# A change to a kernel

A Trainium2 kernel in Tile. Each change is traced through the code before it is run; then its result is given, and at the end why.

## The inputs

From the reference program:

~~~python
D_MODEL = 2048
BATCH = 1
SEQ = 512
DEPTH = 1
GRID_W = 64
CTX_LEN = 256
HEAD_DIM = 128
GDN_HEADS = 8
ATTN_HEADS = 8
KV_HEADS = 2
GQA_GROUP = ATTN_HEADS // KV_HEADS
GDN_WIDTH = GDN_HEADS * HEAD_DIM
ATTN_WIDTH = ATTN_HEADS * HEAD_DIM
KV_WIDTH = KV_HEADS * HEAD_DIM
MIX_WIDTH = GDN_WIDTH + ATTN_WIDTH
IN_COLS = 3 * GDN_WIDTH + GDN_WIDTH + 4 * GDN_HEADS + ATTN_WIDTH + 2 * KV_WIDTH + ATTN_WIDTH
CONV_K = 5
CHUNK = 64
Q_BLOCK = 128
ROPE_THETA = 10000.0
ROPE_HALF = HEAD_DIM // 4
EPS = 1e-6
kernel_name = 'hymba_style_gdn_gqa_diffusion_block'
_drawn_inputs = setup_inputs
def setup_inputs(seed: int = 0) -> dict:
    key = jax.random.key(seed)
    ks = jax.random.split(key, 16)
    nrm = jax.random.normal
    dt = jnp.exp(jax.random.uniform(ks[10], (DEPTH, 2, GDN_HEADS), minval=np.log(1e-3), maxval=np.log(1e-1)))
    return {
        'x': nrm(ks[0], (BATCH, SEQ, D_MODEL), jnp.float32),
        'c': nrm(ks[1], (BATCH, D_MODEL), jnp.float32),
        'ctx': nrm(ks[2], (BATCH, CTX_LEN, D_MODEL), jnp.float32),
        'c_ctx': nrm(ks[3], (D_MODEL,), jnp.float32),
        'w_ada': nrm(ks[4], (DEPTH, D_MODEL, 3 * D_MODEL), jnp.float32) * D_MODEL ** -0.5,
        'b_ada': nrm(ks[5], (DEPTH, 3 * D_MODEL), jnp.float32) * 0.02,
        'norm_w': 1.0 + 0.02 * nrm(ks[6], (DEPTH, D_MODEL), jnp.float32),
        'w_in': nrm(ks[7], (DEPTH, D_MODEL, IN_COLS), jnp.float32) * D_MODEL ** -0.5,
        'conv_w': nrm(ks[8], (DEPTH, CONV_K, 3 * GDN_WIDTH), jnp.float32) * CONV_K ** -0.5,
        'a_log': jnp.log(jax.random.uniform(ks[9], (DEPTH, 2, GDN_HEADS), minval=1.0, maxval=16.0)),
        'dt_bias': dt + jnp.log(-jnp.expm1(-dt)),
        'gdn_norm_w': 1.0 + 0.02 * nrm(ks[11], (DEPTH, HEAD_DIM), jnp.float32),
        'q_norm_w': 1.0 + 0.02 * nrm(ks[12], (DEPTH, HEAD_DIM), jnp.float32),
        'k_norm_w': 1.0 + 0.02 * nrm(ks[13], (DEPTH, HEAD_DIM), jnp.float32),
        'w_out': nrm(ks[14], (DEPTH, MIX_WIDTH, D_MODEL), jnp.float32) * MIX_WIDTH ** -0.5,
        'final_norm_w': 1.0 + 0.02 * nrm(ks[15], (D_MODEL,), jnp.float32),
    }
def setup_inputs(seed=0):
    import zlib
    import numpy as np
    out = dict(_drawn_inputs(seed))
    spreads = {}
    factors = {'b_ada': 3.036,
     'norm_w': 6.168,
     'gdn_norm_w': 8.0,
     'q_norm_w': 8.0,
     'k_norm_w': 8.0,
     'final_norm_w': 2.754}
    for name, (base, spread) in spreads.items():
        noise = np.random.default_rng([zlib.crc32(name.encode()), seed]).standard_normal(out[name].shape)
        drawn = base * np.exp(spread * noise) if base else spread * noise
        out[name] = __import__('jax').numpy.asarray(drawn.astype(out[name].dtype))
    for name, factor in factors.items():
        out[name] = (out[name] * factor).astype(out[name].dtype)
    return out
~~~

## The kernel

This version passes the check below. Parts that the changes do not touch are left out, as marked.

~~~python
from contextlib import ExitStack
import numpy as np
import concourse.bass as bass
import concourse.tile as tile
from concourse import mybir
F32 = mybir.dt.float32
F32R = mybir.dt.float32r
AF = mybir.ActivationFunctionType
ALU = mybir.AluOpType
AX = mybir.AxisListType
PS = bass.MemoryType.PSUM
DR = bass.MemoryType.DRAM
D = 2048
KT = D // 128
CA_BUFS = 1
FS, FV, FQ, FR = 4, 3, 1, 2
GB = 4
NZA = 5
SEQ = 512
CTX = 256
NTOK = SEQ + CTX
NH = 8
EPS = 1e-6
# ... lines 24 to 26 left out
def shape_constants():
# ... lines 28 to 37 left out
    t0, t1 = blocks(le, ge), blocks(ge, le)
    eye = np.eye(128, dtype=np.float32)
    s0, s1 = t1 - eye, t0 - eye
    ones = np.ones((128, 128), np.float32)
    q = np.arange(128)[:, None] % 32
    m16 = ((q < 16) & (np.arange(32)[None, :] >= 16)).astype(np.float32)
    cmain = np.concatenate([eye, ones, m0, m1, m16], 1).astype(np.float32)
# ... lines 45 to 53 left out
    ss = np.stack([-sin, sin], 2).reshape(SEQ, 128)
# ... lines 55 to 57 left out
def build(tc, a):
    nc = tc.nc
    V, S, G, T, SY = nc.vector, nc.scalar, nc.gpsimd, nc.tensor, nc.sync
# ... lines 61 to 63 left out
    def pool(name, bufs=1, **kw):
        return es.enter_context(tc.tile_pool(name=name, bufs=bufs, **kw))
    dram = pool("dram", 1, space=DR)
    cst = pool("cst", 1)
    wp = pool("wp", 1)
    PP = pool("psl", 2, space=PS)
# ... lines 70 to 72 left out
    NG = KT // 2
# ... lines 74 to 76 left out
    hh = (hhL, hhC)
    xts, hls = {}, {}
# ... lines 79 to 82 left out
    def hl(m, k):
        return hls[m, k // 2][:, k % 2]
    def hpass(k, hi, lo):
        return (hi, [t[:, k] for t in hh]), (hi, [hl(m, k) for m in range(2)]), (lo, [t[:, k] for t in hh])
    cmain = cst.tile([128, 416], F32, name="cmain")
    SY.dma_start(cmain, a["cmain"])
    ident, ones = cmain[:, 0:128], cmain[:, 128:256]
# ... lines 90 to 94 left out
    for p_ in (0.5, -0.5):
        expo[p_] = cst.tile([128, 8], F32, name=f"expo{int(p_ * 2) + 1}")
# ... lines 97 to 102 left out
    def split(raw, nm, lo_eng=None):
        hi = wp.tile([128, 512], F32R, tag="whi", bufs=3, name=f"whi_{nm}")
        lo = wp.tile([128, 512], F32R, tag="wlo", bufs=3, name=f"wlo_{nm}")
        S.copy(hi, raw)
        (lo_eng or G).tensor_tensor(out=lo, in0=raw, in1=hi, op=ALU.subtract)
        return hi, lo
    def wpiece(src, nm, shape, lo_eng=None):
        raw = wp.tile([128, 512], F32, tag="wraw", bufs=3, name=f"wraw_{nm}")
# ... lines 111 to 120 left out
        T.matmul(out, lhsT=lh, rhs=rh, start=start, stop=False, skip_group_check=True)
        T.matmul(out, lhsT=lh, rhs=rl, start=False, stop=False, skip_group_check=True)
        T.matmul(out, lhsT=ll, rhs=rh, start=False, stop=stop, skip_group_check=True)
    def proj_tile(col, nm, pl, pc=None):
        for _ in proj_steps(col, nm, pl, pc):
            pass
    def proj_steps(col, nm, pl, pc=None):
        for kq in range(4):
# ... lines 129 to 132 left out
            def one(out, m, k, n, lw, rt):
                T.matmul(out, lhsT=lw, rhs=rt[m], start=k == 0 and n == 0, stop=k == KT - 1 and n == 2,
                         skip_group_check=True)
            if pc is not None and kq == 0:
                for out, m, n_ in ((pl, 0, SEQ), (pc, 1, CTX)):
# ... lines 138 to 141 left out
            for x in passes:
                one(pl, 0, *x)
                if pc is not None:
                    one(pc, 1, *x)
                yield SEQ if pc is None else SEQ + CTX
    es_g = ExitStack()
    PC = es_g.enter_context(tc.tile_pool(name="psc", bufs=1, space=PS))
    PG = es_g.enter_context(tc.tile_pool(name="psg", bufs=1, space=PS))
    PB = es_g.enter_context(tc.tile_pool(name="psb", bufs=1, space=PS))
    PQ = es_g.enter_context(tc.tile_pool(name="psq", bufs=1, space=PS))
    def gtile(shape, nm):
        return PG.tile(shape, F32, tag="g", name=nm)
    def btile(shape, nm):
# ... lines 155 to 165 stand in the diff
        off = n - SEQ
        if not ctx:
            raw = raw[:, CTX + 2:]
        acc = cvp.tile([128, 770], F32, tag="cacc", bufs=CA_BUFS, name=f"cacc_{nm}")
        acc = acc[:, :n]
        def w(j):
            return cvT[:, j * 24 + t:j * 24 + t + 1]
        e = raw[:, 2:]
        S.activation(acc, raw[:, 0:n], AF.Copy, scale=w(0))
        for i0, m in ((off, SEQ), (0, CTX))[:2 if ctx else 1]:
            for j in range(1, 5):
                x = acc[:, i0:i0 + m]
                V.scalar_tensor_tensor(out=x, in0=raw[:, i0 + j:i0 + j + m], scalar=w(j), in1=x,
                                       op0=ALU.mult, op1=ALU.add)
        if ctx:
# ... lines 181 to 186 stand in the diff
    def silu(eng, out, x, t):
        eng.scalar_tensor_tensor(out=out, in0=t, scalar=1.0, in1=x, op0=ALU.add, op1=ALU.mult)
    def mul(eng, out, x, y):
        eng.tensor_tensor(out=out, in0=x, in1=y, op=ALU.mult)
    es_u = ExitStack()
    up = es_u.enter_context(tc.tile_pool(name="up", bufs=1, side="right", reuse_waits="tile"))
    UUs = [up.tile([128, 12, 128], F32, name="UU0")]
    G.memset(UUs[0], 0.0)
# ... lines 195 to 202 left out
    px_ = es_x.enter_context(tc.tile_pool(name="px", bufs=1, side="right", reuse_waits="tile"))
    xraw = [px_.tile([128, 774], F32, name=f"xraw{i}") for i in range(2)]
    es0 = ExitStack()
    p0 = es0.enter_context(tc.tile_pool(name="p0", bufs=1))
    vrow = p0.tile([97, 128], F32, name="vrow")
    crow = p0.tile([120, 128], F32, name="crow")
# ... lines 209 to 211 left out
    def vec_columns():
        pv = gtile([128, 512], "pv")
        T.transpose(out=pv[:, 0:97], in_=vrow, identity=ident[:97, :97])
        T.transpose(out=pv[:, 128:248], in_=crow, identity=ident[:120, :120])
        V.tensor_copy(vT, pv[:, 0:97])
        V.tensor_scalar(out=cvT, in0=pv[:, 128:248], scalar1=0.5, scalar2=None, op0=ALU.mult)
        G.memset(cs, 0.0)
        S.activation(sg, vT[:, 64:96], AF.Tanh, scale=0.5)
        V.tensor_scalar(out=sg, in0=sg, scalar1=0.5, scalar2=0.5, op0=ALU.mult, op1=ALU.add)
        for m in range(2):
            mul(V, cs[:, :, m:m + 1], vT[:, 64 + 16 * m:80 + 16 * m].unsqueeze(2), sg[:, 16 * m:16 * m + 16].unsqueeze(2))
        V.tensor_copy(scol, cs[:, :, 0])
        V.tensor_scalar(out=b1, in0=vT[:, 16:32], scalar1=1.0, scalar2=None, op0=ALU.add)
    es_p0 = ExitStack()
    es_p0.enter_context(tc.manual_schedule(engines={mybir.EngineType.PE}))
    BIG = 6
    def big(shape, nm):
        return p0.tile(shape, F32, tag="big", bufs=BIG, name=nm)
    xss = []
    for t in range(6):
# ... lines 232 to 260 stand in the diff
            for i in range(4):
                c0 = (k + i) * 128
                T.transpose(out=tp[:, i], in_=xt_[:, c0:c0 + 128], identity=ident)
            for i in range(0, 4, 2):
                p_ = (k + i) // 2
# ... lines 266 to 277 stand in the diff
            return v[:, k0:k0 + n].unsqueeze(2).to_broadcast([128, n, 2])
        ada_ps = gtile([128, 512], f"ada{g}")
        for j in range(KT // rows):
            wt = big([128, rows, 2, 256], f"wada{g}_{j}")
            for s in range(2):
                src = w_ada[j * rows * 128:(j + 1) * rows * 128, s * D + k0 * 128:s * D + k0 * 128 + 256]
                SY.dma_start(wt[:, :, s], src.rearrange("(k p) c -> p k c", p=128))
            for r in range(rows):
# ... lines 286 to 292 stand in the diff
        yield
        tp = gtile([128, 4, 128], f"adat{g}")
        for i in range(4):
            T.transpose(out=tp[:, i], in_=part[:, i * 128:(i + 1) * 128], identity=ident)
        V.tensor_reduce(out=md.rearrange("p s i m -> p (s i) m"),
                        in_=tp.rearrange("p a (g m) -> p a m g", g=4)[:, :, 0:2], axis=AX.X, op=ALU.add)
        V.tensor_tensor(out=md[:, 0], in0=md[:, 0], in1=vec(vT), op=ALU.add)
        V.tensor_tensor(out=md[:, 1], in0=md[:, 1], in1=vec(b1), op=ALU.add)
        mul(V, md[:, 1], md[:, 1], vec(vT[:, 48:64]))
    wg = p0.tile([128, KT, 32], F32, name="wg")
    w0 = {}
    def first_weights(k):
        rows = w_in[k * 128:(k + 1) * 128]
        src = rows[:, 0:2048].rearrange("p (s c) -> p s c", s=2)[:, :, 0:256]
        hi, lo = wpiece(src, f"w0_{k}", 256)
        raw, vhi, vlo = [p0.tile([128, 128], t_, tag=i, bufs=3, name=f"{i}{k}")
                         for i, t_ in (("w0r", F32), ("w0h", F32R), ("w0l", F32R))]
        SY.dma_start(raw, rows[:, COL_V:COL_V + 128])
        S.copy(vhi, raw)
        G.tensor_tensor(out=vlo, in0=raw, in1=vhi, op=ALU.subtract)
        w0[k] = (hi[:, 0], vhi, hi[:, 1]), (lo[:, 0], vlo, lo[:, 1])
    hfs = {}
    def make_h(p_):
        md = mds[p_]
# ... lines 317 to 336 stand in the diff
                              (1, 0, vlat, cctx[:, 1]), (0, 1, qlat1, None)):
            for n, (lw, rt) in enumerate(hpass(k, hi[s], lo[s])):
                lw = lw[:, c * 128:(c + 1) * 128]
                fi, la = k == 0 and n == 0, k == KT - 1 and n == 2
                T.matmul(pl, lhsT=lw, rhs=rt[0], start=fi, stop=la, skip_group_check=True)
                if pcx is not None:
# ... lines 343 to 348 stand in the diff
    adv = p0.tile([128, 2, 8, 2, 6], F32, name="adv")
# ... lines 350 to 357 stand in the diff
            V.tensor_copy(gso[:, p_lo:p_lo + n // 2, 0], v[:, 0:n // 2])
            V.tensor_copy(gso[:, p_lo:p_lo + n // 2, 1], v[:, n // 2:n][:, ::-1])
        yield
        gtp = gtile([128, 6, 32], "gtp")
        for p in range(6):
            T.transpose(out=gtp[:, p], in_=gso[:, p].rearrange("g h t -> g (h t)"), identity=ident[:32, :32])
        S.activation(adt[:, 0], adt[:, 0], AF.Exp)
        for hf_ in range(2):
            pr = slice(64 * hf_, 64 * hf_ + 64)
            for v in range(2):
                d = v if hf_ == 0 else 1 - v
                src = gtp[pr].rearrange("t p (k d h) -> t d k h p", k=2, d=2)[:, d]
                V.tensor_copy(gx[pr, :, :, v], src)
                s2 = adt[pr].rearrange("t k (d h) -> t d k h", d=2)[:, d].unsqueeze(3).to_broadcast([64, 2, 8, 6])
                V.tensor_copy(adv[pr, :, :, v], s2)
        S.activation(gsc["beta"], flat(gx[:, 0]), AF.Tanh, scale=0.5)
        V.tensor_scalar(out=gsc["beta"], in0=gsc["beta"], scalar1=0.5, scalar2=0.5, op0=ALU.mult, op1=ALU.add)
        V.tensor_tensor(out=zg, in0=flat(gx[:, 1]), in1=flat(adv[:, 1]), op=ALU.add)
# ... lines 376 to 388 stand in the diff
        first_weights(k)
    SY.dma_start(wg, w_in[:, COL_G:COL_G + 32].rearrange("(k p) c -> p k c", p=128))
    make_h(0)
    klat = PP.tile([128, SEQ], F32, tag="pl", name="klat0")
    vlat = PP.tile([128, SEQ], F32, tag="pl", name="vlat0")
    qlat = stile([128, SEQ], "qlat0", "o")
    klat1 = stile([128, SEQ], "klat1", "k")
    qlat1 = stile([128, SEQ], "qlat1", "s")
    cctx = PC.tile([128, 2, CTX], F32, tag="pc", name="cctx0")
    cctx1 = btile([128, 2, CTX], "cctx1")
# ... lines 399 to 405 stand in the diff
            if k == 8:
                SY.dma_start(ctri, a["ctri"])
# ... lines 408 to 424 stand in the diff
    growd = dram.tile([2, 96, 64], F32, name="growd")
    def gates(h0, h1):
        n = (h1 - h0) * 12
        nm = f"_{h0}"
        cols = slice(h0 * 12, h1 * 12)
        z, u, s_, w_ = [t[:, cols] for t in (zg, ug, s_g, w_g)]
        gg = gg_[:, h0:h1]
        V.tensor_scalar(out=s_, in0=u, scalar1=2.0, scalar2=None, op0=ALU.add)
        V.reciprocal(s_, s_)
        mul(V, s_, s_, u)
        mul(V, w_, s_, s_)
        V.tensor_scalar(out=u, in0=w_, scalar1=1.0 / 17.0, scalar2=None, op0=ALU.mult)
        for d in (15, 13, 11, 9, 7, 5, 3):
            V.scalar_tensor_tensor(out=u, in0=u, scalar=1.0 / d, in1=w_, op0=ALU.add, op1=ALU.mult)
        V.scalar_tensor_tensor(out=u, in0=u, scalar=1.0, in1=s_, op0=ALU.add, op1=ALU.mult)
        V.tensor_scalar(out=u, in0=u, scalar1=2.0, scalar2=None, op0=ALU.mult)
        V.scalar_tensor_tensor(out=z, in0=z, scalar=0.0, in1=u, op0=ALU.max, op1=ALU.add)
        V.scalar_tensor_tensor(out=flat(gg), in0=z, scalar=-1.0, in1=ag[:, cols], op0=ALU.mult, op1=ALU.mult)
# ... lines 443 to 446 left out
        for v in range(2):
            for s in range(2):
                T.matmul(gcv[:, s, :, v], lhsT=tri[2 * s + v], rhs=gg[:, :, v], start=True, stop=True,
                         skip_group_check=True)
        for hf_ in range(2):
            pr = slice(64 * hf_, 64 * hf_ + 64)
# ... lines 453 to 460 left out
        V.tensor_scalar(out=gsc["negeg"][:, cols], in0=gsc["negeg"][:, cols], scalar1=-1.0, scalar2=None, op0=ALU.mult)
        yield
        gtr = gtile([n, 128], "gtr" + nm)
        T.transpose(out=gtr, in_=gsc["gcum"][:, cols], identity=ident)
# ... lines 465 to 509 left out
    def gdn_prep(h):
# ... lines 511 to 519 left out
        ss = gp.tile([128, 10], F32, tag="ss", bufs=2, name=f"ss{nm}")
        NT = gp.tile([128, 6, 64], F32, tag="NT", bufs=1, name=f"NT{nm}")
        jk = NT[:, 0:2].rearrange("p a b -> p (a b)")
        t1 = gtile([128, 4, 128], f"t1{nm}")
# ... lines 524 to 545 left out
        V.tensor_scalar(out=sk[0:64, 2:6], in0=ss[0:64, 0:4], scalar1=EPS, scalar2=None, op0=ALU.add)
        V.tensor_scalar(out=sk[64:128, 2:6], in0=ss[64:128, 4:8], scalar1=EPS, scalar2=None, op0=ALU.add)
        V.tensor_scalar(out=sk[:, 0:2], in0=ss[:, 8:10], scalar1=EPS, scalar2=None, op0=ALU.add)
        V.tensor_scalar(out=sq[64:128], in0=ss[64:128, 0:4], scalar1=EPS, scalar2=EPS * 128.0,
                        op0=ALU.add, op1=ALU.mult)
        V.tensor_scalar(out=sq[0:64], in0=ss[0:64, 4:8], scalar1=EPS, scalar2=EPS * 128.0,
                        op0=ALU.add, op1=ALU.mult)
# ... lines 553 to 555 left out
        G.tensor_tensor(out=vin, in0=sk, in1=expo[0.5][:, :6], op=ALU.pow)
        cc = gp.tile([128, 3, 12], F32, tag="cc", bufs=2, name=f"cc{nm}")
        V.tensor_tensor(out=cc[:, 0].rearrange("p (v q) -> p v q", v=2),
                        in0=gsc["beta"][:, col].rearrange("p (v q) -> p v q", v=2),
                        in1=rk2.unsqueeze(1).to_broadcast([128, 2, 6]), op=ALU.mult)
        V.tensor_scalar(out=cc[:, 1], in0=cc[:, 0], scalar1=-1.0, scalar2=None, op0=ALU.mult)
        mul(V, cc[:, 2], cc[:, 0], gsc["esuf"][:, col])
        G.tensor_tensor(out=gr, in0=gr, in1=gsc["gcum"][:, col].unsqueeze(2).to_broadcast([128, 12, 64]),
                        op=ALU.subtract)
# ... lines 565 to 577 left out
        for s in range(2):
            pr = slice(64 * s, 64 * s + 64)
# ... lines 580 to 582 left out
        V.tensor_tensor(out=gr, in0=gr, in1=cc[:, 1].unsqueeze(2).to_broadcast([128, 12, 64]), op=ALU.mult)
# ... lines 584 to 613 left out
        with tc.high_priority(offset=1500):
# ... lines 615 to 638 left out
        V.transpose(out=flat3(DT), in_=flat3(DD))
# ... lines 640 to 697 left out
    def gdn_scan(h):
# ... lines 699 to 707 left out
        steps = [(0, 0), (0, 1), (1, 1), (1, 0)] + [(0, p) for p in range(2, 6)] + [(1, p) for p in range(5, 1, -1)]
        for si, (v, p) in enumerate(steps):
# ... lines 710 to 714 left out
            halves = ((slice(0, 64), dt_), (slice(64, 128), db))
# ... lines 716 to 719 left out
            else:
                ks = kss[:, si % 2].rearrange("q (d e) -> q d e", d=2)
                r = gp2.tile([128, 128], F32, tag="r", bufs=1, name=f"r{nm}_{si}")
                if lat:
                    T.matmul(ks[:, dt_], lhsT=kq[:, p - 2], rhs=st[:, dt_], start=True, stop=True,
                             skip_group_check=True)
                    T.matmul(ks[:, db], lhsT=kq[:, 9 - p], rhs=st[:, db], start=True, stop=True,
                             skip_group_check=True)
                else:
                    T.matmul(ks, lhsT=kc[:, p].rearrange("c s t -> c (s t)"), rhs=st, start=True, stop=True,
                             skip_group_check=True)
# ... lines 731 to 738 left out
                if lat:
                    with tc.high_priority(offset=1000):
                        for (rows, _), d in zip(halves, (db, dt_)):
                            S.activation(oq[rows, v, p - 2], ks[rows, d], AF.Copy,
                                         scale=gsc["egsw"][rows, gcol:gcol + 1])
# ... lines 744 to 764 left out
            if lat:
                T.matmul(o[:, p - 2], lhsT=IB[:, v * 4 + p - 2], rhs=vn, start=v == 0 and p == 2, stop=v == 1,
                         skip_group_check=True)
# ... lines 768 to 771 left out
        G.tensor_tensor(out=oq[:, 1], in0=osb, in1=oq[:, 1], op=ALU.add)
        V.tensor_tensor(out=osb, in0=oq[:, 1], in1=o, op=ALU.add)
        for p in range(4):
            S.activation(jk, osb[:, p], AF.Square, accum_out=ms[:, p:p + 1])
        V.scalar_tensor_tensor(out=ms, in0=ms, scalar=1.0 / 128.0, in1=sq, op0=ALU.mult, op1=ALU.add)
# ... lines 777 to 786 left out
    A = {}
# ... lines 788 to 800 left out
        V.tensor_scalar(out=ss[:, :n], in0=ss[:, :n], scalar1=1.0 / 128.0, scalar2=EPS, op0=ALU.mult, op1=ALU.add)
        power(ss[:, :n], -0.5)
        V.tensor_tensor(out=out, in0=ps, in1=ss[:, :n].unsqueeze(2).to_broadcast([128, n, 128]), op=ALU.mult)
# ... lines 804 to 807 left out
        V.tensor_tensor(out=y, in0=y, in1=t2, op=ALU.add)
    def split_from(ps_ap, hi, lo):
        S.copy(hi, ps_ap)
        V.tensor_tensor(out=lo, in0=ps_ap, in1=hi, op=ALU.subtract)
# ... lines 812 to 815 left out
    def attn_prep():
# ... lines 817 to 835 left out
        def normed(tp, n, nm, tb, out):
            ss = gp.tile([128, 10], F32, tag="ss", bufs=2, name=f"ss{nm}")
# ... lines 838 to 848 left out
        for kv in range(2):
# ... lines 850 to 857 left out
            for t0, n in parts:
                yield
                tp = transposes(chs, t0, n, bank(f"vtp{kv}{t0}")[:, :n])
                split_from(tp, vah[:, t0:t0 + n, kv * 128:kv * 128 + 128], val[:, t0:t0 + n, kv * 128:kv * 128 + 128])
            chs = load(kvd[1], "kvch10", NTOK) if kv == 0 else load(qad[0], "qc0", SEQ)
            for t0, n in parts:
                yield
                src = kn[:, base + t0:base + t0 + n].rearrange("p t d -> p (t d)")
                tp = transposes(src, 0, n, bank(f"ktp{kv}{t0}")[:, :n])
                sl = slice(t0 * 128, (t0 + n) * 128)
# ... lines 868 to 873 left out
        A["qt"] = [apr.tile([128, SEQ], F32R, tag=i, bufs=2, name=f"{i}0") for i in ("qTh", "qTl")]
        split_from(tp.rearrange("p t c -> p (t c)"), *A["qt"])
    F1, F2, F3 = 3900, 2700, 3200
    PREP_AT = (0, 2, 4, 6, 8, 10, 12, 27, 29, 31, 33)
    def soon():
# ... lines 879 to 899 stand in the diff
    fed = set()
    def feed_k(h):
        pl = PP.tile([128, SEQ], F32, tag="pl", name=f"kl{h}")
        pc = PC.tile([128, CTX], F32, tag="pc", name=f"kx{h}")
        yield from proj_steps(COL_K + h * 128, f"k{h}", pl, pc)
        gdn_post_k(h, take(pl, pc))
    def feed_q(h):
        pl = PP.tile([128, SEQ], F32, tag="pl", name=f"ql{h}")
        yield from proj_steps(COL_Q + h * 128, f"q{h}", pl)
        gdn_post_q(h, take(pl, None))
    def feed_v(h):
        pl = PP.tile([128, SEQ], F32, tag="pl", name=f"vl{h}")
        pc = PC.tile([128, CTX], F32, tag="pc", name=f"vx{h}")
        yield from proj_steps(COL_V + h * 128, f"v{h}", pl, pc)
        gdn_post_v(h, take(pl, pc))
        fed.add(h)
    def feed_kva(i):
        pl = PP.tile([128, SEQ], F32, tag="pl", name=f"kvl{i}")
        pc = PC.tile([128, CTX], F32, tag="pc", name=f"kvx{i}")
# ... lines 919 to 924 left out
    def feed_out(col, nm, dst):
        pl = PP.tile([128, SEQ], F32, tag="pl", name=f"{nm[0]}al{nm[1:]}")
# ... lines 927 to 966 left out
        for _ in gen:
# ... lines 968 to 970 left out
    with first_of_all():
        next(g0, None)
    pull(22000)
    with first_of_all():
        next(g0, None)
    pull(3000)
    with first_of_all():
        next(g0, None)
    prep = gdn_prep(0)
    for i, n in enumerate((3000, 5500, 5500, 4000, 14000, 6000)):
        pull(n)
        next(prep, None)
        if i == 4:
            gdn_post_k(1, raws[3])
    gdn_post_q(1, raws[4])
    es_x.close()
    run(g1, 3000, 9000, 8000)
# ... lines 988 to 994 stand in the diff
        while (h + 1 if h + 1 < NH else "kva") not in fed:
            pull(1)
        scan = gdn_scan(h)
        if h + 1 < NH:
            prep, prep_at = gdn_prep(h + 1), PREP_AT
        else:
# ... lines 1001 to 1003 left out
            apr = es_p.enter_context(tc.tile_pool(name="apr", bufs=1, side="right", reuse_waits="tile"))
            prep, prep_at = attn_prep(), range(1, 36, 2)
        slot = 0
        for n in scan:
            if n is None:
                break
            pull(n)
            if slot in prep_at:
                next(prep, None)
            if slot == 6 and tail is not None:
                next(tail, None)
            slot += 1
        for _ in prep:
# ... lines 1017 to 1019 left out
    next(tail, None)
    for _ in feed:
# ... lines 1022 to 1025 left out
    apm = es_a2.enter_context(tc.tile_pool(name="apm", bufs=1, reuse_waits="tile"))
    mh = [apm.tile([128, SEQ], F32R, name=f"mh{i}") for i in range(1)]
    ml = [apm.tile([128, SEQ], F32R, name=f"ml{i}") for i in range(1)]
    es_M = ExitStack()
    Mp = es_M.enter_context(tc.tile_pool(name="Mp", bufs=1, reuse_waits="tile"))
    M = [Mp.tile([128, SEQ], F32, name=f"M{i}") for i in range(16)]
# ... lines 1032 to 1038 stand in the diff
    def attn_q(h):
# ... lines 1040 to 1062 stand in the diff
    def attn_qt(h, qn):
        tp = transposes(qn.rearrange("p t d -> p (t d)"), 0, 4, ttile([128, 4, 128], f"qtp2{h}"))
# ... lines 1065 to 1095 stand in the diff
        for qi in range(2):
            for jj in range(2):
                j = j2 * 2 + jj
                T.transpose(out=tp3[:, jj, qi * 128:qi * 128 + 128],
                            in_=prs[qi][:, j * 128:j * 128 + 128], identity=ident)
        pth = ap_.tile([128, 2, 256], F32R, tag="pth", bufs=3, name=f"pth{h}_{qp}_{j2}")
        ptl = ap_.tile([128, 2, 256], F32R, tag="ptl", bufs=3, name=f"ptl{h}_{qp}_{j2}")
        split_from(tp3, pth, ptl)
        return pth, ptl
    def attn_spread(h, qp, dg):
        ov = ttile([128, 256], f"ov{h}_{qp}")
        T.matmul(ov, lhsT=ones, rhs=dg.rearrange("p a b -> p (a b)"), start=True, stop=True)
        over = ap_.tile([128, 256], F32, tag="ov", bufs=2, name=f"ov{h}_{qp}")
        S.copy(over, ov)
        return over
    def attn_values(h, qp, pts, over):
        kv = h // 4
        op = PSt.tile([128, 256], F32, tag="o", name=f"o{h}_{qp}")
# ... lines 1114 to 1117 left out
        if (h, qp) in early:
# ... lines 1119 to 1126 left out
        S.activation(e, pl, AF.Tanh, scale=0.5)
# ... lines 1128 to 1131 left out
        for qp in range(2):
# ... lines 1133 to 1138 left out
    zs = list(range(8)) + list(range(8 + NZA, 16))
    def z_piece(n):
# ... lines 1141 to 1143 left out
        return wpiece(src, f"z{i}_{kq}", 128)
    def fillers():
        pieces = [z_piece(0), z_piece(1)]
        over = None
        yield
        for n in range(4 * len(zs)):
            i, kq = zs[n // 4], n % 4
            if n + 2 < 4 * len(zs):
                pieces.append(z_piece(n + 2))
            if kq == 2 and outs:
                gate_out(*outs.pop(0))
            hi, lo = pieces.pop(0)
            if kq == 0:
                pl = PP.tile([128, SEQ], F32, tag="pl", name=f"zl{i}")
            for k4 in range(4):
                k = kq * 4 + k4
# ... lines 1160 to 1170 stand in the diff
            over = i, pl
        z_over(*over)
    def gate_out(c, acc, row):
        pr = PP.tile([128, 512], F32, tag="pl", name=f"gater{c}")
# ... lines 1175 to 1181 stand in the diff
            raw = ap_.tile([128, 512], F32, tag="graw", bufs=GB, name=f"graw{i}")
            SY.dma_start(raw, w_ada[k * 128:(k + 1) * 128, 2 * D + c * 512:2 * D + c * 512 + 512])
            return raw
        def bias(c):
            row = ap_.tile([128, 512], F32, tag="ze", bufs=2, name=f"grow{c}")[0:1]
            SY.dma_start(row, a["b_ada"][:, 2 * D + c * 512:2 * D + c * 512 + 512])
            return row
        raws = [load(i) for i in range(GB - 1)]
        acc = last = None
        yield
        for i in range(4 * KT):
            c, k = divmod(i, KT)
            raw = raws.pop(0)
            if k == 0:
                last, acc = acc, ap_.tile([128, 512], F32, tag="gacc", bufs=2, name=f"gacc{c}")
            if k == 0:
                V.tensor_scalar(out=acc, in0=raw, scalar1=scol[:, k:k + 1], scalar2=None, op0=ALU.mult)
            else:
                V.scalar_tensor_tensor(out=acc, in0=raw, scalar=scol[:, k:k + 1], in1=acc, op0=ALU.mult, op1=ALU.add)
            if i + GB - 1 < 4 * KT:
                raws.append(load(i + GB - 1))
            if k == 3 and c:
                outs.append((c - 1, last, bias(c - 1)))
            yield
        outs.append((3, acc, bias(3)))
# ... lines 1207 to 1209 left out
    for i in range(NZA):
        SY.dma_start(M[8 + i], zad[i])
    rows = gate_rows()
    next(rows)
    gen = fillers()
    es_m4 = ExitStack()
# ... lines 1216 to 1224 stand in the diff
        h, qp = divmod(u, 2)
        more = h + 1 < NH
        prs, pts = None, []
# ... lines 1228 to 1248 stand in the diff
            silu(V, M[8 + u], M[8 + u], e)
            early.update(((u, 0), (u, 1)))
        fill(FQ)
        if more:
            if qp == 0:
                qns = attn_norm(h + 1, qcs.pop(h + 1))
                next(qns)
                if h + 3 < NH:
# ... lines 1257 to 1264 stand in the diff
        pass
    for o_ in outs:
        gate_out(*o_)
    es_m4.close()
    es_p0.close()
    es_p.close()
    es_h.close()
    es_m = ExitStack()
    mp = es_m.enter_context(tc.tile_pool(name="mp", bufs=1, side="right", reuse_waits="tile"))
    for i in range(16):
        if i >= 1:
            mh.append(mp.tile([128, SEQ], F32R, name=f"mh{i}"))
            ml.append(mp.tile([128, SEQ], F32R, name=f"ml{i}"))
        S.copy(mh[i], M[i])
        V.tensor_tensor(out=ml[i], in0=M[i], in1=mh[i], op=ALU.subtract)
    es_M.close()
    es_o = ExitStack()
    op_ = es_o.enter_context(tc.tile_pool(name="op", bufs=1, reuse_waits="tile"))
# ... lines 1283 to 1297 left out
        S.activation(tt, y, AF.Square, accum_out=fss[:, t, c:c + 1])
        mul(V if c == 3 else G, y, y, fwb[:, cs_])
    for c in range(4):
# ... lines 1301 to 1313 left out
        for k in range(KT):
            hi = op_.tile([128, 512], F32R, name=f"wlh{k}")
            lo = op_.tile([128, 512], F32R, name=f"wll{k}")
            raw = op_.tile([128, 512], F32, tag="rawl", bufs=2, name=f"rawl{k}")
# ... lines 1318 to 1321 left out
        for t in range(4):
# ... lines 1323 to 1328 left out
            V.tensor_reduce(out=f, in_=fss[:, t], axis=AX.X, op=ALU.add)
            V.tensor_scalar(out=f, in0=f, scalar1=1.0 / D, scalar2=EPS, op0=ALU.mult, op1=ALU.add)
            power(f, -0.5)
            for q in range(2):
                qs = slice(q * 1024, q * 1024 + 1024)
                if q == 0:
                    S.activation(yx[:, t, qs], yx[:, t, qs], AF.Copy, scale=f)
                else:
                    V.tensor_scalar(out=yx[:, t, qs], in0=yx[:, t, qs], scalar1=f, scalar2=None, op0=ALU.mult)
                SY.dma_start(a["out"][0, t * 128:t * 128 + 128, qs], yx[:, t, qs])
    es_o.close()
    es_m.close()
    es_a2.close()
    es.close()
_INS = ["x", "c", "ctx", "c_ctx", "w_ada", "b_ada", "norm_w", "w_in", "conv_w", "a_log", "dt_bias",
        "gdn_norm_w", "q_norm_w", "k_norm_w", "w_out", "final_norm_w"]
# ... lines 1345 to 1351 stand in the diff
        arr = np.ascontiguousarray(arr)
        arrays[f"in_{name}"] = arr
        aps[name] = nc.dram_tensor(f"in_{name}", arr.shape, mybir.dt.from_np(arr.dtype), kind="ExternalInput").ap()
    aps["out"] = nc.dram_tensor("out_y", (1, SEQ, D), F32, kind="ExternalOutput").ap()
    with tile.TileContext(nc) as tc:
        build(tc, aps)
    r = run_bass_kernel_spmd(nc, [arrays], core_ids=[0])
    return r.results[0]["out_y"]
~~~

## The check

Each version is built for the chip and then run in the instruction-level simulator with its race detector on. The run must end, and the outputs must be finite and agree with the reference within bounds. A version can fail by a data race, a semaphore race, a deadlock, NaN or inf, wrong values, a read of memory that it has not written, or a refusal by the build. The simulator fills memory that was never written with NaN and refuses most reads of bytes that still belong to an earlier tile. Tile gives a tile its slot at its first write; tiles of one tag take their slots in the order in which the code first writes them, while other ready work may be reordered; a deadlock over slots is found when the kernel is built.

## Change 1, to the kernel above

~~~diff
--- before.py
+++ after.py
@@ -155,11 +155,12 @@
         return PB.tile(shape, F32, tag="b", name=nm)
     def stile(shape, nm, tag):
         return PQ.tile(shape, F32, tag=tag, name=nm)
-    def take(pl, pc, raw=None):
+    def take(pl, pc, raw=None, eng=None):
         raw = next_craw() if raw is None else raw
+        copy = S.copy if eng is None else eng.tensor_copy
         if pc is not None:
-            S.copy(raw[:, 2:2 + CTX], pc)
-        S.copy(raw[:, CTX + 4:CTX + 4 + SEQ], pl)
+            copy(raw[:, 2:2 + CTX], pc)
+        copy(raw[:, CTX + 4:CTX + 4 + SEQ], pl)
         return raw
     def conv(t, nm, raw, ctx):
         n = SEQ + (CTX + 2 if ctx else 0)
@@ -181,6 +182,8 @@
             S.activation(e[:, :CTX], acc[:, :CTX], AF.Tanh)
         S.activation(e[:, off:off + SEQ], acc[:, off:], AF.Tanh)
         return acc, e, off
+    def zero(t):
+        S.activation(t, cmain[:, 0:1].to_broadcast([128, t.shape[-1]]), AF.Copy, scale=0.0)
     def power(x, p):
         n = x.shape[-1]
         G.tensor_tensor(out=x, in0=x, in1=expo[p][:, :n], op=ALU.pow)
@@ -232,29 +235,21 @@
         xt_ = big([128, D], f"xs{t}")
         SY.dma_start(xt_, a["ctx"][0, t * 128:(t + 1) * 128] if t < 2 else a["x"][0, (t - 2) * 128:(t - 1) * 128])
         xss.append(xt_)
-        if t == 1:
-            SY.dma_start(vrow[64:80], a["c"].rearrange("b (k p) -> (b k) p", p=128))
-            SY.dma_start(vrow[80:96], a["c_ctx"].rearrange("(k p) -> k p", p=128))
-            SY.dma_start(vrow[0:48], a["b_ada"].rearrange("b (k p) -> (b k) p", p=128))
-            SY.dma_start(vrow[48:64], a["norm_w"].rearrange("b (k p) -> (b k) p", p=128))
-            SY.dma_start(vrow[96:97], a["gdn_norm_w"])
-            SY.dma_start(crow, a["conv_w"][0].rearrange("j (t p) -> (j t) p", p=128))
+    SY.dma_start(vrow[64:80], a["c"].rearrange("b (k p) -> (b k) p", p=128))
+    SY.dma_start(vrow[80:96], a["c_ctx"].rearrange("(k p) -> k p", p=128))
+    SY.dma_start(vrow[0:48], a["b_ada"].rearrange("b (k p) -> (b k) p", p=128))
+    SY.dma_start(vrow[48:64], a["norm_w"].rearrange("b (k p) -> (b k) p", p=128))
+    SY.dma_start(vrow[96:97], a["gdn_norm_w"])
+    SY.dma_start(crow, a["conv_w"][0].rearrange("j (t p) -> (j t) p", p=128))
     banks = [lambda nm: stile([128, 4, 128], nm, "k"), lambda nm: stile([128, 4, 128], nm, "s"),
              lambda nm: stile([128, 4, 128], nm, "o"), lambda nm: btile([128, 4, 128], nm)]
     ssx = p0.tile([128, 6], F32, name="ssx")
-    ssh = p0.tile([128, 6, 2], F32, name="ssh")
+    rb = p0.tile([128, NTOK], F32, name="rb")
     def turn(t):
         xt_ = xss[t]
-        for q in range(2):
-            junk = p0.tile([128, D // 2], mybir.dt.bfloat16, tag="junk", bufs=1, name=f"junk{t}{q}")
-            S.activation(junk, xt_[:, q * 1024:q * 1024 + 1024], AF.Square, accum_out=ssh[:, t, q:q + 1])
-        V.tensor_tensor(out=ssx[:, t:t + 1], in0=ssh[:, t, 0:1], in1=ssh[:, t, 1:2], op=ALU.add)
-        V.tensor_scalar(out=ssx[:, t:t + 1], in0=ssx[:, t:t + 1], scalar1=1.0 / D, scalar2=EPS,
-                        op0=ALU.mult, op1=ALU.add)
-        power(ssx[:, t:t + 1], -0.5)
-        for eng, c0, c1 in ((V, 0, 1536), (G, 1536, 2048)):
-            eng.tensor_scalar(out=xt_[:, c0:c1], in0=xt_[:, c0:c1], scalar1=ssx[:, t:t + 1], scalar2=None,
-                              op0=ALU.mult)
+        junk = p0.tile([128, D], mybir.dt.bfloat16, tag="junk", bufs=1, name=f"junk{t}")
+        r = ssx[:, t:t + 1]
+        S.activation(junk, xt_, AF.Square, accum_out=r)
         m, tok = (1, t * 128) if t < 2 else (0, t * 128 - CTX)
         for k in range(0, KT, 4):
             tp = banks[k // 4](f"xt{t}_{k}")
@@ -266,12 +261,22 @@
                 if (m, p_) not in xts:
                     xts[m, p_] = low_tile(m, p_, F32, "x")
                 dst = xts[m, p_][:, :, tok:tok + 128]
-                if p_ in (2, 5, 7):
+                if p_ == 5:
                     S.copy(dst, tp[:, i:i + 2])
                 else:
                     V.tensor_copy(dst, tp[:, i:i + 2])
+        V.tensor_scalar(out=r, in0=r, scalar1=1.0 / D, scalar2=EPS, op0=ALU.mult, op1=ALU.add)
+        power(r, -0.5)
+        rd = p0.tile([128, 128], F32, tag="rd", bufs=2, name=f"rd{t}")
+        V.tensor_scalar(out=rd, in0=ident, scalar1=r, scalar2=None, op0=ALU.mult)
+        return rd
+    def spread(t, rd):
+        rp = gtile([128, 128], f"rp{t}")
+        T.matmul(rp, lhsT=ones, rhs=rd, start=True, stop=True)
+        t0 = (t + 4) % 6 * 128
+        S.copy(rb[:, t0:t0 + 128], rp)
     mds = {}
-    def ada(g):
+    def ada(g, halves=False):
         n, k0, rows = 2, 2 * g, 4
         md = mds[g] = p0.tile([128, 2, 2, 2], F32, tag="md", bufs=4, name=f"md{g}")
         def vec(v):
@@ -286,7 +291,7 @@
                 kk = j * rows + r
                 T.matmul(ada_ps[32 * r:32 * r + 32], lhsT=cs[:, kk], rhs=wt[:, r].rearrange("p s c -> p (s c)"),
                          start=kk < 4, stop=kk >= KT - 4, skip_group_check=True)
-            if j == 1:
+            if j == 1 and halves:
                 yield
         part = p0.tile([128, 512], F32, tag="part", bufs=2, name=f"part{g}")
         V.tensor_copy(part, ada_ps)
@@ -317,20 +322,25 @@
         for i in range(2):
             k = 2 * p_ + i
             hf = hfs[k] = p0.tile([128, NTOK], F32, tag="hf", bufs=3, name=f"hf{k}")
-            for m_, t0, t1 in ((0, CTX, NTOK), (1, 0, CTX)):
-                V.tensor_scalar(out=hf[:, t0:t1], in0=xts[m_, p_][:, i], scalar1=md[:, 1, i, m_:m_ + 1],
-                                scalar2=md[:, 0, i, m_:m_ + 1], op0=ALU.mult, op1=ALU.add)
-                S.copy(hh[m_][:, k], hf[:, t0:t1])
+            for m_, t0, t1 in ((0, 0, SEQ), (1, SEQ, NTOK)):
+                V.scalar_tensor_tensor(out=hf[:, t0:t1], in0=xts[m_, p_][:, i], scalar=md[:, 1, i, m_:m_ + 1],
+                                       in1=rb[:, t0:t1], op0=ALU.mult, op1=ALU.mult)
+                S.activation(hh[m_][:, k], hf[:, t0:t1], AF.Identity, bias=md[:, 0, i, m_:m_ + 1])
         for m_ in range(2):
             hls[m_, p_] = low_tile(m_, p_, F32R, "h")
-        for k in (2 * p_, 2 * p_ + 1):
-            for m_, t0, t1 in ((0, CTX, NTOK), (1, 0, CTX)):
-                V.tensor_tensor(out=hl(m_, k), in0=hfs[k][:, t0:t1], in1=hh[m_][:, k], op=ALU.subtract)
+        for i in range(2):
+            k = 2 * p_ + i
+            for m_, t0, t1 in ((0, 0, SEQ), (1, SEQ, NTOK)):
+                V.scalar_tensor_tensor(out=hl(m_, k), in0=hfs[k][:, t0:t1], scalar=md[:, 0, i, m_:m_ + 1],
+                                       in1=hh[m_][:, k], op0=ALU.add, op1=ALU.subtract)
     def gate_sums(p_):
-        for k in (2 * p_, 2 * p_ + 1):
+        for i in range(2):
+            k = 2 * p_ + i
             for j in range(3):
                 T.matmul(gps[32 * j:32 * j + 32], lhsT=wg[:, k], rhs=hfs[k][:, 256 * j:256 * j + 256],
                          start=False, stop=k == KT - 1, skip_group_check=True)
+            T.matmul(gps[96:128, 0:2], lhsT=wg[:, k], rhs=mds[p_][:, 0, i], start=False, stop=k == KT - 1,
+                     skip_group_check=True)
     def project(k):
         hi, lo = w0[k]
         for s, c, pl, pcx in ((2, 0, klat, cctx[:, 0]), (2, 1, klat1, cctx1[:, 0]), (0, 0, qlat, None),
@@ -343,6 +353,7 @@
                     T.matmul(pcx, lhsT=lw, rhs=rt[1], start=fi and s != 1, stop=la, skip_group_check=True)
             yield
     gsb = p0.tile([32, NTOK], F32, name="gsb")
+    gsh = p0.tile([32, 2], F32, name="gsh")
     gso = p0.tile([32, 6, 2, 64], F32, name="gso")
     gx = p0.tile([128, 2, 8, 2, 6], F32, name="gx")
     adt = p0.tile([128, 2, 16], F32, name="adt")
@@ -350,8 +361,11 @@
     def flat(t):
         return t.rearrange("p h v q -> p (h v q)")
     def gates_in():
+        V.tensor_copy(gsh, gps[96:128, 0:2])
         for j in range(3):
-            V.tensor_copy(gsb[:, 256 * j:256 * j + 256], gps[32 * j:32 * j + 32])
+            c0 = (j + 1) % 3 * 256
+            V.tensor_scalar(out=gsb[:, c0:c0 + 256], in0=gps[32 * j:32 * j + 32], scalar1=gsh[:, j // 2:j // 2 + 1],
+                            scalar2=None, op0=ALU.add)
         for lo_c, n in ((0, 4), (4, 8)):
             v = gsb[:, lo_c * 64:(lo_c + n) * 64].rearrange("p (c t) -> p c t", t=64)
             p_lo = 0 if n == 4 else 2
@@ -376,13 +390,17 @@
         V.tensor_copy(ag, flat(adv[:, 0]))
         V.scalar_tensor_tensor(out=ug, in0=zg, scalar=-1.0, in1=zg, op0=ALU.mult, op1=ALU.min)
         S.activation(ug, ug, AF.Exp)
+    rds = []
     for t in range(6):
-        turn(t)
+        rds.append(turn(t))
         if t == 1:
             vec_columns()
+        if t:
+            spread(t - 1, rds[t - 1])
         if t == 4:
-            first = ada(0)
+            first = ada(0, True)
             next(first)
+    spread(5, rds[5])
     next(first)
     next(first, None)
     for k in range(2):
@@ -399,7 +417,8 @@
     gps = cctx1[:, 1]
     for g in range(NG):
         slot = 0
-        ahead = ada(g + 1) if g + 1 < NG else gates_in()
+        ahead = ada(g + 1, g < 2) if g + 1 < NG else gates_in()
+        steps = (5, 9, 10) if g < 2 else (6, 8) if g == 2 else (3, 5)
         for k in (2 * g, 2 * g + 1):
             if k + 2 < KT:
                 first_weights(k + 2)
@@ -408,17 +427,20 @@
                 SY.dma_start(adt[:, 0], a["a_log"].rearrange("b d h -> b (d h)").to_broadcast([128, 16]))
                 SY.dma_start(adt[:, 1], a["dt_bias"].rearrange("b d h -> b (d h)").to_broadcast([128, 16]))
             for _ in project(k):
-                if slot == (3 if g == 0 else 0):
+                if slot == (0 if g + 1 == NG else steps[0]):
                     gate_sums(g)
                 if g + 1 < NG:
-                    if slot in (2, 4, 6):
+                    if slot in steps:
                         next(ahead, None)
-                    if slot == 6:
-                        make_h(g + 1)
+                        if slot == steps[-1]:
+                            make_h(g + 1)
                 elif slot == 1:
                     with tc.high_priority(offset=2500):
                         next(ahead)
                 slot += 1
+        if g < 2:
+            next(ahead, None)
+            make_h(g + 1)
     with tc.high_priority(offset=2500):
         next(ahead, None)
     es0.close()
@@ -879,21 +901,22 @@
         return tc.high_priority(offset=1500)
     def first_of_all():
         return tc.high_priority(offset=2500)
-    raws = [take(klat, cctx[:, 0]), take(qlat, None), take(vlat, cctx[:, 1]),
-            take(klat1, cctx1[:, 0], xraw[0]), take(qlat1, None, xraw[1])]
+    with tc.high_priority(offset=4000):
+        raws = [take(klat, cctx[:, 0]), take(qlat, None), take(vlat, cctx[:, 1], None, V),
+                take(klat1, cctx1[:, 0], xraw[0]), take(qlat1, None, xraw[1])]
     gdn_post_k(0, raws[0])
     gdn_post_q(0, raws[1])
     gdn_post_v(0, raws[2])
     gp = es_g.enter_context(tc.tile_pool(name="gp", bufs=1, reuse_waits="tile"))
     ktoks = [gp.tile([128, 6, 2, 128], F32, name=f"ktok{i}") for i in range(2)]
     for i in range(2):
-        G.memset(ktoks[i], 0.0)
+        zero(ktoks[i].rearrange("p a s d -> p (a s d)"))
     nd2s = [dram.tile([48, 32, 32], F32, name=f"nd2{i}") for i in range(2)]
     for t in nd2s:
         SY.dma_start(t, UUs[0][0:48, 0:8].rearrange("p a b -> p (a b)").rearrange("p (j i) -> p j i", i=32))
     IBs = [gp.tile([128, 8, 128], F32, name=f"IB{i}") for i in range(2)]
     for i in range(2):
-        G.memset(IBs[i], 0.0)
+        zero(IBs[i].rearrange("p a d -> p (a d)"))
     kvd = dram.tile([4, 128, NTOK], F32, name="kvd")
     qad = dram.tile([NH, 128, SEQ], F32, name="qad")
     zad = dram.tile([NZA, 128, SEQ], F32, name="zad")
@@ -988,7 +1011,7 @@
     es1.close()
     gp2 = es_g.enter_context(tc.tile_pool(name="gp2", bufs=1, reuse_waits="tile"))
     UUs.append(gp2.tile([128, 12, 128], F32, name="UU1"))
-    G.memset(UUs[1], 0.0)
+    zero(UUs[1].rearrange("p a d -> p (a d)"))
     run(prep, 5000, 30000, 5000, 7000, 6000)
     tail = None
     for h in range(NH):
@@ -1032,7 +1055,6 @@
     ap_ = es_p.enter_context(tc.tile_pool(name="ap", bufs=1, reuse_waits="tile"))
     PSs = es_p.enter_context(tc.tile_pool(name="pss", bufs=1, space=PS, reuse_waits="tile"))
     PSt = es_p.enter_context(tc.tile_pool(name="pst", bufs=1, space=PS, reuse_waits="tile"))
-    SC = 128.0 ** -0.5
     def ttile(shape, nm):
         return PSt.tile(shape, F32, tag="t", bufs=2, name=nm)
     kTh, kTl, vah, val = [A[i] for i in ("kTh", "kTl", "vah", "val")]
@@ -1040,23 +1062,23 @@
         qc = ap_.tile([128, SEQ], F32, tag="qc", bufs=2, name=f"qc{h}")
         SY.dma_start(qc, qad[h])
         return qc
+    scs = {0: ap_.tile([128, 4], F32, name="sc0")}
+    G.memset(scs[0], 128.0 ** -0.5)
     def attn_norm(h, qc):
         tp = transposes(qc, 0, 4, ttile([128, 4, 128], f"qtp{h}"))
         qn = ap_.tile([128, 4, 128], F32, tag="qn", bufs=1, name=f"qn{h}")
-        ss = ap_.tile([128, 4], F32, tag="hss", bufs=2, name=f"hss{h}")
+        ss = scs[h] = ap_.tile([128, 4], F32, tag="hss", bufs=2, name=f"hss{h}")
         jk = ap_.tile([128, 128], mybir.dt.bfloat16, tag="hjk", bufs=1, name=f"hjk{h}")
         S.copy(qn, tp)
         for t in range(4):
             S.activation(jk, qn[:, t], AF.Square, accum_out=ss[:, t:t + 1])
-        V.tensor_scalar(out=ss, in0=ss, scalar1=1.0 / 128.0, scalar2=EPS, op0=ALU.mult, op1=ALU.add)
+        V.tensor_scalar(out=ss, in0=ss, scalar1=128.0 * EPS, scalar2=None, op0=ALU.add)
         power(ss, -0.5)
-        yield qn
-        mul(V, qn, qn, ss.unsqueeze(2).to_broadcast([128, 4, 128]))
+        yield
         t2 = ap_.tile([128, 4, 128], F32, tag="rt2", bufs=1, name=f"rt2{h}")
         tb = A["tab"]
         mul(V, t2.rearrange("p t (a s r) -> p (t a) s r", a=2, s=2), swapped(qn),
             tb[:, 1].rearrange("p t (a s r) -> p (t a) s r", a=2, s=2))
-        yield qn
         mul(V, qn, qn, tb[:, 0])
         V.tensor_tensor(out=qn, in0=qn, in1=t2, op=ALU.add)
         yield qn
@@ -1065,31 +1087,32 @@
         qt = [apr.tile([128, SEQ], F32R, tag=i, bufs=2, name=f"{i}{h}") for i in ("qTh", "qTl")]
         split_from(tp.rearrange("p t c -> p (t c)"), *qt)
         return qt
-    def attn_scores(h, qp, qTh, qTl):
+    def attn_scores(h, qp, qTh, qTl, sc):
         kv = h // 4
         sp = PSs.tile([128, 2 * NTOK], F32, tag="s", name=f"s{h}_{qp}")
         sos = [sp[:, qi * NTOK:(qi + 1) * NTOK] for qi in range(2)]
-        mxs = [ap_.tile([128, 2], F32, tag="mx", bufs=4, name=f"mx{h}_{qp}_{qi}") for qi in range(2)]
         for qi in range(2):
             qsl = slice((qp * 2 + qi) * 128, (qp * 2 + qi + 1) * 128)
             for c0, c1 in (((0, 512), (512, 768)) if qi == 0 else ((0, 256), (256, 768))):
                 mm3(sos[qi][:, c0:c1], qTh[:, qsl], qTl[:, qsl], kTh[:, kv, c0:c1], kTl[:, kv, c0:c1], True, True)
-        for qi in range(2):
-            V.tensor_reduce(out=mxs[qi][:, 0:1], in_=sos[qi], axis=AX.X, op=ALU.max)
-            V.tensor_scalar(out=mxs[qi][:, 0:1], in0=mxs[qi][:, 0:1], scalar1=-SC, scalar2=None, op0=ALU.mult)
-        return sos, mxs
-    def attn_exp(h, qp, sos, mxs):
+        mx = ap_.tile([128, 2, 2], F32, tag="mx", bufs=3, name=f"mx{h}_{qp}")
+        V.tensor_reduce(out=mx[:, 0], in_=sp.rearrange("p (a c) -> p a c", a=2), axis=AX.X, op=ALU.max)
+        V.scalar_tensor_tensor(out=mx[:, 0], in0=mx[:, 0], scalar=-1.0, in1=sc[:, 2 * qp:2 * qp + 2],
+                               op0=ALU.mult, op1=ALU.mult)
+        return sos, mx
+    def attn_exp(h, qp, sos, mx, sc):
         prs = []
         for qi in range(2):
             pr = ap_.tile([128, NTOK], F32, tag="pr", bufs=4, name=f"pr{h}_{qp}_{qi}")
-            S.activation(pr, sos[qi], AF.Exp, bias=mxs[qi][:, 0:1], scale=SC, accum_out=mxs[qi][:, 1:2])
+            S.activation(pr, sos[qi], AF.Exp, bias=mx[:, 0, qi:qi + 1], scale=sc[:, 2 * qp + qi:2 * qp + qi + 1],
+                         accum_out=mx[:, 1, qi:qi + 1])
             prs.append(pr)
-        return prs, mxs
-    def attn_over(h, qp, mxs):
+        return prs
+    def attn_over(h, qp, mx):
         dg = ap_.tile([128, 2, 128], F32, tag="dg", bufs=2, name=f"dg{h}_{qp}")
-        for qi in range(2):
-            V.reciprocal(mxs[qi][:, 1:2], mxs[qi][:, 1:2])
-            V.tensor_scalar(out=dg[:, qi], in0=ident, scalar1=mxs[qi][:, 1:2], scalar2=None, op0=ALU.mult)
+        V.reciprocal(mx[:, 1], mx[:, 1])
+        V.tensor_tensor(out=dg, in0=ident.unsqueeze(1).to_broadcast([128, 2, 128]),
+                        in1=mx[:, 1].unsqueeze(2).to_broadcast([128, 2, 128]), op=ALU.mult)
         return dg
     def attn_pt(h, qp, prs, j2):
         tp3 = ttile([128, 2, 256], f"pt{h}_{qp}_{j2}")
@@ -1160,11 +1183,6 @@
                 for m, (lw, rt) in enumerate(((hi[:, k4], hhL[:, k]), (hi[:, k4], hl(0, k)), (lo[:, k4], hhL[:, k]))):
                     T.matmul(pl, lhsT=lw, rhs=rt, start=k == 0 and m == 0, stop=k == KT - 1 and m == 2,
                              skip_group_check=True)
-                if n >= 2 and k4 % 2 == 0:
-                    pace[0] += 66
-                    while pace[0] >= 8 * len(zs) - 12:
-                        pace[0] -= 8 * len(zs) - 12
-                        next(rows, None)
                 if over is not None and k == 1:
                     z_over(*over)
                 yield
@@ -1175,7 +1193,7 @@
         T.matmul(pr[0:32], lhsT=ones[:, 0:32], rhs=acc, start=True, stop=True)
         V.tensor_tensor(out=row, in0=row, in1=pr[0:1], op=ALU.add)
         SY.dma_start(grd[:, c * 512:c * 512 + 512], row)
-    outs, pace = [], [0]
+    outs = []
     def gate_rows():
         def load(i):
             c, k = divmod(i, KT)
@@ -1216,9 +1234,12 @@
     es_m4.enter_context(tc.manual_schedule(engines={mybir.EngineType.Activation, mybir.EngineType.DVE,
                                                     mybir.EngineType.Pool}))
     next(gen)
-    def fill(n):
-        for _ in range(n):
-            next(gen, None)
+    def fill(n, gates=0):
+        for i in range(max(n, gates)):
+            if i < n:
+                next(gen, None)
+            if i < gates:
+                next(rows, None)
     qt = A["qt"]
     before = None
     for u in range(2 * NH + 1):
@@ -1228,21 +1249,18 @@
         if before is not None:
             pts = [attn_pt(before[0], before[1], before[2], j2) for j2 in range(2)]
         if h < NH:
-            sos, mxs = attn_scores(h, qp, *qt)
+            sos, mx = attn_scores(h, qp, *qt, scs[h])
         if before is not None:
             pts.append(attn_pt(before[0], before[1], before[2], 2))
-            over = attn_spread(before[0], before[1], before[3])
+            over = attn_spread(before[0], before[1], dg)
         if h < NH:
-            prs, mxs = attn_exp(h, qp, sos, mxs)
-            if qp == 1 and more:
-                next(qns)
-            fill(FS + 5 * (before is None))
+            prs = attn_exp(h, qp, sos, mx, scs[h])
             if qp == 1 and more:
                 qn = next(qns)
+            fill(FS + 5 * (before is None), 2)
         if before is not None:
-            fill(FV)
+            fill(FV, 2)
             attn_values(before[0], before[1], pts, over)
-        dg = attn_over(h, qp, mxs) if h < NH else None
         if u < NZA:
             e = ap_.tile([128, SEQ], F32, tag="ze", bufs=2, name=f"zae{u}")
             S.activation(e, M[8 + u], AF.Tanh, scale=0.5)
@@ -1257,8 +1275,10 @@
                     qcs[h + 3] = attn_q(h + 3)
             else:
                 qt = attn_qt(h + 1, qn)
+        if h < NH:
+            dg = attn_over(h, qp, mx)
         fill(FR)
-        before = h, qp, prs, dg
+        before = h, qp, prs
     for _ in gen:
         pass
     for _ in rows:
@@ -1345,7 +1365,7 @@
 def kernel(**inputs):
     import concourse.bacc as bacc
     from concourse.bass_utils import run_bass_kernel_spmd
-    nc = bacc.Bacc("TRN2", target_bir_lowering=False, num_devices=1, dynamic_dma_scratch_size=2048)
+    nc = bacc.Bacc("TRN2", target_bir_lowering=False, num_devices=1, dynamic_dma_scratch_size=1024)
     arrays, aps = {}, {}
     cmain, ctri, rope = shape_constants()
     for name, arr in [(n, inputs[n]) for n in _INS] + [("cmain", cmain), ("ctri", ctri), ("rope", rope)]:
~~~

### Trace

1. The hunks, in order:
- `take` gains `eng`; `copy` is `S.copy` or `eng.tensor_copy`. Touches the raw conv buffers and the projection PSUM tiles.
- `zero(t)` is new: ScalarE Copy with scale 0.0 from `cmain[:, 0:1]`.
- The `vrow`/`crow` loads move behind the six `xs` loads.
- `ssh` goes and `rb` [128,768] comes. `turn` squares whole rows, transposes unscaled x, and returns a diagonal `rd` (bufs 2). `spread` puts `rp{t}` in a `gtile` and copies it to `rb`.
- `ada` gets `halves`, which makes its middle yield conditional.
- `make_h` applies `rb`, with latents at 0:512 and ctx at 512:768. `gate_sums` adds a matmul into `gps[96:128, 0:2]`. `gates_in` adds `gsh` and permutes columns.
- The start-up loop calls `spread(t - 1, ...)` and `ada(0, True)`; the main loop gets `steps`.
- The takes run at high priority, vlat's on V. The ktok, IB and UU1 memsets become `zero`.
- Attention: `scs` row scales, a joint `mx` tile (bufs 3), `attn_over` moved later, `fill(n, gates)` in place of `pace`.
- DMA scratch goes from 2048 to 1024.

2. `take` and `zero`. `vlat` and `cctx` are PSUM fp32, which VectorE may read, and the output is SBUF. `zero` reads `cmain[:, 0:1]`, filled by `SY.dma_start(cmain, a["cmain"])` with finite 0/1 values, so the product is 0. The view of `ktoks` has 6*2*128 = 1536 elements, matching the broadcast to `t.shape[-1]`. Both close.

3. Is `rb` in the order that `make_h` reads? `t0 = (t + 4) % 6 * 128` gives t=0: 512, t=1: 640, t=2: 0, t=3: 128, t=5: 384. The two ctx tiles land in 512:768 and the latents in 0:512, as in `((0, 0, SEQ), (1, SEQ, NTOK))`. `ones.T @ rd` puts r_j in column j of every partition. The layout closes.

4. Which slot does `rp{t}` take? `gtile` returns `PG.tile(shape, F32, tag="g", name=nm)` from the pool `psg` with `bufs=1`, so there is one slot for `pv`, every `rp`, every `ada_ps` and every `adat`.
The loop by hand:
- t=0: `turn(0)`; no spread, since `if t:` is false.
- t=1: `turn(1)`, `vec_columns()` writes `pv`, then `spread(0)` writes `rp0`. `pv` ends with the reads inside `vec_columns`, all traced before `rp0`.
- t=2, 3: `rp1`, `rp2`, each read once by `S.copy(rb[...], rp)`.
- t=4: `turn(4)`, `spread(3)` writes `rp3`, then `first = ada(0, True)` and `next(first)`.

5. What has `next(first)` left behind? `ada_ps = gtile([128, 512], "ada0")`. The loop has KT // rows = 4 trips. Trips j=0 and j=1 issue matmuls for kk = 0..7, with `start=kk < 4` and no stop. At j=1 with `halves` true the generator yields. So `ada0` has its first write and holds the only "g" slot. Still to come are the matmuls of kk = 8..15 and the read `V.tensor_copy(part, ada_ps)`.

6. What comes next on PE? At t=5: `turn(5)`, whose transposes use `banks` (tags k, s, o and b, not g), then `spread(4, rds[4])`. That takes `gtile([128, 128], "rp4")` and writes it with `T.matmul(rp, lhsT=ones, rhs=rd, ...)`. After the loop `spread(5, rds[5])` does so for `rp5`. Only then does the second `next(first)` trace kk = 8..15.

7. Could the scheduler put `ada0`'s remaining matmuls ahead of `rp4`? Nothing in their data forbids it: they read `cs` and the `wada0_*` tiles. But `es_p0.enter_context(tc.manual_schedule(engines={mybir.EngineType.PE}))` was entered before this loop and is closed only near the end by `es_p0.close()`. PE is therefore kept in the written order: ada kk 0..7, transposes of t=5, `rp4`, `rp5`, ada kk 8..15.
- `rp4`'s matmul needs the "g" slot, so it waits for `ada0`'s release.
- That release waits for all accessors of `ada0`, kk = 8..15 and the `part` copy among them.
- kk = 8..15 stand behind `rp4` on PE.
This is a closed cycle, independent of timing.

8. Could a second bank save it? Tags: "pl" with 2 buffers, "pc" 1, "g" 1, "b" 1, and `PQ` tags k, s, o 1 each, in all 8 banks of the 8 that the Trainium skill's PSUM page gives. No spare bank exists for a second "g" slot, and `bufs=1` is literal. In the old loop `next(first)` at t=4 was followed only by `turn(5)`, which wrote no gtile, so the half-filled `ada0` stood in nobody's way.

9. Remaining places: the generator counts. `project` yields 5 times per k, so slots run 0..9. For g<2 the steps 5 and 9 give two nexts, slot 10 never comes, and the block after the loop gives the third with `make_h`. For g=2, (6, 8) gives the two that `ada(3, False)` needs; g=3..6 use (3, 5). At g=7, `gate_sums(7)` at slot 0 precedes `gates_in` at slot 1. These close.

10. Is the new `gps[96:128, 0:2]` sum started correctly? `klat1`'s ctx matmul at k=0 (slot 1) has start set and covers all 128 partitions, clearing the bits of its whole bank in all four quadrants, by the PSUM page. `gate_sums(0)` at slot 5 comes later, so its first write there overwrites. In `gates_in`, j=0,1 use scalar column 0 (latents, going to 256 and 512) and j=2 uses column 1 (ctx, going to 0). The sum wg·(hf + shift) is complete. Closed.

11. `hf` has 3 buffers. `make_h(g+1)` follows `gate_sums(g)` in every branch, so reuse of `hf{2g}` by `hf{2g+3}` finds its readers already issued. `hl` adds the same shift before subtracting `hh`. No second cycle here.

12. Attention: rsqrt(sum + 128·EPS) equals rsqrt(mean + EPS)/sqrt(128), so per-row `sc` replaces `SC`; head 0 has a normalised `qt` and a 128^-0.5 constant. `attn_norm` now yields twice and is advanced twice, the second giving `qn`. `dg` is made at the end of unit u and read by `attn_spread` in u+1, and exists for u=16 from u=15. `fill` gives `rows` 2 + 15*4 + 2 = 64 nexts, and `for _ in rows:` drains what is left. These close.

13. Space: `rb` adds 3072 B, `junk` 2048 B and `rd` 1024 B in `p0`, while the scratch setting falls by 1024. The total cannot be formed because allocating lines are left out, so a refusal for space stays possible but unsupported.

14. Weighing: the cycle of steps 5 to 7 rests on printed lines and holds on every schedule that keeps PE in order. It is met in the start-up phase, when slots are assigned at build. The space question is only a possibility. The forecast is a deadlock over the single "g" slot between `ada0` and `rp4`.

Verdict before the run: it deadlocks (chance of passing: 4 in 100).

### Result

The version deadlocked.

~~~text
DeadlockException: Deadlock detected!
Tile rp4_420 (needed by I-421, InstMatmult from kernel.py::275) is waiting for a slot of tag 'g' of pool 'psg' (bufs=1); all of that tag's slots are held by ada0_371.
Tile whi_w0_3_537 (needed by I-539, InstTensorCopy from kernel.py::106) is waiting for a slot of tag 'whi' of pool 'wp' (bufs=3); all of that tag's slots are held by whi_w0_0_453, whi_w0_1_465, whi_w0_2_501.
Tile w0h3_542 (needed by I-545, InstTensorCopy from kernel.py::316) is waiting for a slot of tag 'w0h' of pool 'p0' (bufs=3); all of that tag's slots are held by w0h0_458, w0h1_470, w0h2_506.
Tile wada2_0_700 (needed by I-701, InstDMACopy from kernel.py::289) is waiting for a slot of tag 'big' of pool 'p0' (bufs=6); all of that tag's slots are held by wada0_2_426, wada0_3_433, wada1_0_563, wada1_1_570, wada1_2_595, wada1_3_602.
Tile wraw_w0_6_773 (needed by I-774, InstDMACopy from kernel.py::114) is waiting for a slot of tag 'wraw' of pool 'wp' (bufs=3); all of that tag's slots are held by wraw_w0_3_535, wraw_w0_4_636, wraw_w0_5_672.
Tile w0r6_779 (needed by I-782, InstDMACopy from kernel.py::315) is waiting for a slot of tag 'w0r' of pool 'p0' (bufs=3); all of that tag's slots are held by w0r3_541, w0r4_642, w0r5_678.
If the tiles on a line above must be live at the same time, raise bufs= for their tag or give some of them another tag.
  line 1376, in kernel: with tile.TileContext(nc) as tc:
~~~

## Trying a fix

Steps 4 to 7 already found it: `rp4_420` waits for the one "g" slot of `psg` held by `ada0_371`, whose last matmuls stand behind `rp4` on PE. The other message lines are queues behind it. `spread` needs another bank; tag "k" is only briefly used there.

~~~diff
--- before.py
+++ after.py
@@ -272,5 +272,5 @@
         return rd
     def spread(t, rd):
-        rp = gtile([128, 128], f"rp{t}")
+        rp = stile([128, 128], f"rp{t}", "k")
         T.matmul(rp, lhsT=ones, rhs=rd, start=True, stop=True)
         t0 = (t + 4) % 6 * 128
~~~

On PE the "k" slot now goes `xt{t+1}_0`, `rp{t}`, `xt{t+2}_0`, and each is released by copies that need nothing later on PE; `klat1` follows `rp5`. Meanwhile `ada0` keeps "g" alone until `part` is copied, and `adat0` follows. No bank is added, and the half-filled start-up sum stays. A space refusal, or a fault in the left-out lines that the deadlock hid, is the main remaining risk. Chance of passing: 77 in 100.

The patched version passed the check.

The run confirms that the deadlock is gone and no other fault of the check follows; the patched version was not run on a chip. For the check the patch cures the fault: the cycle no longer has a shared slot. The early half of `ada0` stays. It gives up some freedom on tag "k", where `xt{t+2}_0` must wait for the copy of `rp{t}`. Starting `ada(0, True)` after `spread(5, rds[5])` would mend it too, untested.

## Why change 1 failed

The deciding rule is that a tile gets its slot at its first write and keeps it until its last access. The first write comes from the check's text and the held slot from the message; the fixed order on PE comes from `manual_schedule` in the code. In the starting kernel only `turn(5)` stood between the two halves of `ada0`, and it wrote no "g" tile.

On a chip. The build stops while the instructions are being ordered, so no program exists and nothing reaches a chip.

The trace in hindsight. Steps 4 to 7 decided it, and the message names exactly their pair. Recounted: kk 0 to 7 before the yield, 2 + 1 + 1 + 1 + 3 = 8 banks, five yields per `project` and 64 calls on `rows` by `fill` all hold. Step 13 left space open because allocating lines are left out. The pass of the patched version, which differs only in the tile of `rp`, settles it, and agrees with the closures of steps 9 to 12 in the simulator.

To carry over. When a change adds a tile on a single-buffer tag near a generator that yields with its own tile of that tag half written, list the tag's first writes between that yield and the tile's last reader. On an engine kept in written order, any such write that stands ahead of the tile's own remaining instructions on that engine closes a cycle.
